# A change to a kernel

A Trainium2 kernel in Tile for eight cores. Each change is traced through the code before it is run; then its result is given, and at the end why.

## The inputs

From the reference program:

~~~python
D_MODEL = 1024
BATCH = 1
SEQ = 1024
DEPTH = 1
CHUNK = 64
Q_BLOCK = 128
SB_HEAD_DIM = 64
SB_HEADS = D_MODEL // 128
SB_WIDTH = SB_HEADS * SB_HEAD_DIM
SSM_WIDTH = D_MODEL // 2
SSM_GROUP = 16
SSM_GROUPS = SSM_WIDTH // SSM_GROUP
SSM_STATE = 64
N_MEM = 256
XA_HEADS = 4
XA_HEAD_DIM = D_MODEL // XA_HEADS
D_FF = 11 * D_MODEL // 4
CONV_WIDTH = 3
RMS_EPS = 1e-6
IN_WIDTH = 3 * SB_WIDTH + SSM_WIDTH + 2 * D_MODEL
kernel_name = "hybrid_stickbreak_s5_memxattn_convffn"
_drawn_inputs = setup_float32
def setup_float32(seed: int = 0) -> dict:
    key = jax.random.key(0)
    ks = jax.random.split(key, 32)
    L, D, G, P, C = DEPTH, D_MODEL, SSM_GROUPS, SSM_STATE, SSM_GROUP
    gain = lambda k: 1.0 + _normal(k, (L, D), 0.05)
    return {
        "x": _normal(ks[0], (BATCH, SEQ, D), 1.0),
        "mem": _normal(ks[1], (BATCH, N_MEM, D), 1.0),
        "norm_mix_pre": gain(ks[2]),
        "norm_mix_post": gain(ks[3]),
        "w_in": _normal(ks[4], (L, D, IN_WIDTH), D ** -0.5),
        "b_gate": _normal(ks[5], (L, 2 * D), 0.01),
        "ssm_a_re": -0.5 + _normal(ks[6], (L, G, P), 0.01),
        "ssm_a_im": jnp.pi * jnp.arange(P, dtype=jnp.float32)[None, None, :] + _normal(ks[7], (L, G, P), 0.01),
        "ssm_log_dt": jax.random.uniform(ks[8], (L, G), jnp.float32, math.log(1e-3), math.log(1e-1)),
        "ssm_b_re": _normal(ks[9], (L, G, P, C), (2 * C) ** -0.5),
        "ssm_b_im": _normal(ks[10], (L, G, P, C), (2 * C) ** -0.5),
        "ssm_c_re": _normal(ks[11], (L, G, C, P), (2 * P) ** -0.5),
        "ssm_c_im": _normal(ks[12], (L, G, C, P), (2 * P) ** -0.5),
        "ssm_d": _normal(ks[13], (L, SSM_WIDTH), 1.0),
        "ssm_w_glu": _normal(ks[14], (L, SSM_WIDTH, SSM_WIDTH), SSM_WIDTH ** -0.5),
        "ssm_b_glu": _normal(ks[15], (L, SSM_WIDTH), 0.01),
        "w_branch_attn": _normal(ks[16], (L, SB_WIDTH, D), SB_WIDTH ** -0.5),
        "w_branch_ssm": _normal(ks[17], (L, SSM_WIDTH, D), SSM_WIDTH ** -0.5),
        "w_out": _normal(ks[18], (L, D, D), D ** -0.5),
        "norm_xa_pre": gain(ks[19]),
        "norm_xa_post": gain(ks[20]),
        "norm_mem": gain(ks[21]),
        "xa_wq": _normal(ks[22], (L, D, D), D ** -0.5),
        "xa_wk": _normal(ks[23], (L, D, D), D ** -0.5),
        "xa_wv": _normal(ks[24], (L, D, D), D ** -0.5),
        "xa_wo": _normal(ks[25], (L, D, D), D ** -0.5),
        "norm_ffn_pre": gain(ks[26]),
        "norm_ffn_post": gain(ks[27]),
        "ffn_w_up": _normal(ks[28], (L, D, 2 * D_FF), D ** -0.5),
        "ffn_conv_w": _normal(ks[29], (L, CONV_WIDTH, 2 * D_FF), CONV_WIDTH ** -0.5),
        "ffn_conv_b": _normal(ks[30], (L, 2 * D_FF), 0.01),
        "ffn_w_down": _normal(ks[31], (L, D_FF, D), D_FF ** -0.5),
    }
def setup_float32(seed=0):
    import zlib
    import numpy as np
    out = dict(_drawn_inputs(seed))
    spreads = {}
    factors = {'b_gate': 8.0,
     'ssm_a_re': 64.0,
     'ssm_b_re': 3.708,
     'ssm_b_im': 3.676,
     'ssm_c_re': 3.647,
     'ssm_c_im': 3.682,
     'ssm_b_glu': 33.472,
     'ffn_conv_b': 7.978}
    for name, (base, spread) in spreads.items():
        noise = np.random.default_rng([zlib.crc32(name.encode()), seed]).standard_normal(out[name].shape)
        drawn = base * np.exp(spread * noise) if base else spread * noise
        out[name] = __import__('jax').numpy.asarray(drawn.astype(out[name].dtype))
    for name, factor in factors.items():
        out[name] = (out[name] * factor).astype(out[name].dtype)
    return out
def setup_inputs():
    return {k: jnp.asarray(v).astype(jnp.bfloat16) for k, v in setup_float32(0).items()}
~~~

## The kernel

This version passes the check below. Parts that the changes do not touch are left out, as marked.

~~~python
import numpy as np
import ml_dtypes
from concourse import mybir
import concourse.bass as bass
from concourse.libnrt import PhysicalAddress
from concourse.replica_groups import get_dma_mask_from_physical, logical_to_physical_core_id
AF = mybir.ActivationFunctionType
OP = mybir.AluOpType
BF = mybir.dt.bfloat16
F32 = mybir.dt.float32
AX = mybir.AxisListType
G8 = [list(range(8))]
EPS = 1e-6
MAGIC = 12582912.0
TWO_PI = 6.2831845
NT = 50 + 258
ARMS = 256
def input_shard_spec():
    a8 = ("core_a", "core_b", "hbm")
    ab = ("core_a", "core_b")
    return {
        "mem": (None, "hbm", None),
# ... lines 23 to 36 left out
def _bf16_consts():
    ident = np.eye(128, dtype=np.float32)
    kk = np.arange(128)[:, None]
    cc = np.arange(128)[None, :]
    negtri = -(kk >= cc).astype(np.float32)
    negones = -np.ones((128, 128), np.float32)
    mask = np.where(kk >= cc, -30000.0, 0.0).astype(np.float32)
    return np.concatenate([ident, negtri, negones, mask], axis=1).astype(ml_dtypes.bfloat16)
# ... lines 45 to 58 left out
def kernel(tc, ins, outs):
    nc = tc.nc
    V, A, PE, GP, SP = nc.vector, nc.scalar, nc.tensor, nc.gpsimd, nc.sync
# ... lines 62 to 64 left out
    K = 1024
    zones = {"misc": [0, 25 * K], "w": [25 * K, 84 * K], "mn": [84 * K, 116 * K],
             "work": [116 * K, 207 * K + 800], "ffn": [116 * K + 11264, 207 * K], "xr": [84 * K, 100 * K], "late": [0, 0]}
    with tc.sbuf_pool(name="S", bufs=1) as S, tc.psum_pool(name="P", bufs=1) as P:
        def T(zone, name, shape, dt=BF, at=None):
            n = 1
            for s in shape[1:]:
                n *= s
            n *= 4 if dt == F32 else 2
            n = (n + 31) // 32 * 32
            if at is None:
                at = zones[zone][0]
                zones[zone][0] += n
                assert zones[zone][0] <= zones[zone][1], (zone, name, zones[zone])
            return S.tile(list(shape), dt, name=name, offset=at)
        def MM(name="mm", shape=(128, 512), dt=F32):
            return P.tile(list(shape), dt, name=name, tag="mm", bufs=4)
        def TP(name="tp"):
            return P.tile([128, 1024], BF, name=name, tag="tp", bufs=2)
        def ACC(name="acc"):
            return P.tile([128, 512], F32, name=name, tag="acc", bufs=2)
        def mm(out, l, r, s, e):
            PE.matmul(out, l, r, start=s, stop=e)
        def fill(n, src):
            ps = ACC("warm")
            for i in range(n):
                mm(ps[:], src[:, 0:128], src[:, 0:512], True, True)
        def xchg(dst, src, rearrange=None, repeat=None, **kw):
            with tc.collective(replica_groups=G8, shared_outs=[dst[:]], sems=1) as cc:
                (r_,) = cc.sems
                if rearrange is not None:
                    n = cc.remote_dma_broadcast_einops(kw.pop("dview", dst[:]), src, remote_sem=r_, rearrange=rearrange, **kw)
                else:
                    n = cc.remote_dma_broadcast_einops(kw.pop("dview", dst[:]), src, remote_sem=r_, repeat=repeat)
                cc.wait_inc(r_, n, acquire=[dst[:]])
        cb = T("misc", "cb", [128, 512])
        ident, negtri, negones, maskm = [cb[:, i * 128:(i + 1) * 128] for i in range(4)]
        vec = T("misc", "vec", [128, 16], F32)
        vec2 = T("misc", "vec2", [128, 34], F32)
        cw = T("misc", "cw", [128, 24], F32)
        small = T("misc", "small", [128, 64], F32)
        sm2 = T("misc", "sm2", [128, 12], F32)
        negh = T("misc", "negh", [128, 8], F32)
        bhalf = T("misc", "bhalf", [128, 8], F32)
        ss = T("misc", "ss", [128, 48], F32)
        rs = T("misc", "rs", [128, 48], F32)
        sq4 = T("misc", "sq4", [128, 8], F32)
        xown = T("misc", "xown", [128, 1024])
        x1 = T("misc", "x1", [128, 1024])
        x2 = T("misc", "x2", [128, 1024])
        gB = [T("misc", f"gB{i}", [128, 1024]) for i in range(3)]
        gates = T("misc", "gates", [128, 8, 2, 128])
        yall = T("misc", "yall", [128, 4, 128])
        oall = T("misc", "oall", [128, 4, 128])
        wout = T("w", "wout", [128, 8, 1024])
        wba = T("w", "wba", [128, 4, 1024])
        wbs = T("w", "wbs", [128, 4, 1024])
        wglu = T("w", "wglu", [128, 4, 512])
        wglp = T("w", "wglp", [128, 4, 4, 128])
        wup0 = zones["w"][0]
        sp = T("w", "sp", [128, 4608])
        sps = T("w", "sps", [128, 3584])
        oT = T("w", "oT", [64, 1024])
        wdn = T("w", "wdn", [128, 3, 1024], at=wup0)
        mn0 = zones["mn"][0]
        Mall = T("mn", "Mall", [128, 8, 8, 128], at=mn0)
        Nall = T("mn", "Nall", [128, 8, 1024], at=mn0 + 16 * K)
        xin = T("mn", "xin", [128, 8, 1024])
        junk = T("mn", "junk", [128, 1024])
        junk2 = T("mn", "junk2", [128, 1024])
        cf = T("mn", "cf", [128, nC])
        ph = T("mn", "ph", [128, 4, NT], F32)
        mag = T("mn", "mag", [128, 4, 50], F32)
        braw = T("mn", "braw", [128, 2, 4, 16])
        craw = T("mn", "craw", [64, 4, 64])
        work0 = zones["work"][0]
        hT = T("work", "hT", [128, 8, 1024])
        wup = T("work", "wup", [128, 8, 704], at=work0)
        rows_g = T("work", "rows_g", [8, 128])
        rows_a = T("work", "rows_a", [8, 128])
        QT = T("work", "QT", [128, 1024])
        KT = T("work", "KT", [128, 1024])
        vsb = T("work", "vsb", [128, 8, 128])
        rows_c = T("work", "rows_c", [34, 128])
        rows_b = T("work", "rows_b", [4, 768])
        wi = T("work", "wi", [128, 8, 4, 64])
        wg = T("work", "wg", [128, 8, 2, 128])
        dtl = T("work", "dtl", [128, 4])
        memt = T("mn", "memt", [128, 1024])
        zones["late"] = [zones["work"][0], zones["work"][0] + 16 * K]
        wq = T("work", "wq", [128, 8, 256])
        wk = T("work", "wk", [128, 8, 256])
        wv = T("work", "wv", [128, 8, 256])
        wo = T("work", "wo", [128, 2, 1024])
        kT = T("work", "kTv", [128, 4, 128])
        def rowsrc(ap):
            return ap.rearrange("(r c) -> r c", c=128)
        w_in = ins["w_in"][0].rearrange("(k p) n -> p k n", p=128)
        xsrc = ins["x"][0].rearrange("(i p) n -> p i n", p=128)
        for lo, n in ((0, 1), (1, 1), (2, 2), (4, 2), (6, 2)):
            SP.dma_start(out=xin[:, lo:lo + n, :], in_=xsrc[:, lo:lo + n, :])
        A.dma_start(out=rows_a[0:4, :].rearrange("g (h p) -> g h p", h=2), in_=ins["ssm_a_re"][0].unsqueeze(1).to_broadcast([4, 2, 64]))
        A.dma_start(out=rows_a[4:8, :].rearrange("g (h p) -> g h p", h=2), in_=ins["ssm_a_im"][0].unsqueeze(1).to_broadcast([4, 2, 64]))
        A.dma_start(out=rows_g[:, :], in_=rowsrc(ins["norm_mix_pre"][0]))
        GP.dma_start(out=cb[:], in_=cb_d[:])
        GP.dma_start(out=dtl[:], in_=ins["ssm_log_dt"][0:1, :].to_broadcast([128, 4]))
        GP.dma_start(out=cf[:], in_=cf_d[:])
        GP.memset(negh[:], -0.5)
# ... lines 173 to 179 left out
        SP.dma_start(out=braw[0:64, 1], in_=ins["ssm_b_im"][0].rearrange("g p c -> p g c"))
        SP.dma_start(out=craw[:, 0:2, :], in_=ins["ssm_c_re"][0].rearrange("g c p -> (g c) p").unsqueeze(1).to_broadcast([64, 2, 64]))
        SP.dma_start(out=craw[:, 2:4, :], in_=ins["ssm_c_im"][0].rearrange("g c p -> (g c) p").unsqueeze(1).to_broadcast([64, 2, 64]))
        SP.dma_start(out=rows_c[30:34, :].rearrange("g (s c) -> g s c", c=16), in_=ins["ssm_d"][0].rearrange("(g c) -> g c", c=16).unsqueeze(1).to_broadcast([4, 8, 16]))
        SP.dma_start(out=rows_c[0:8, :], in_=rowsrc(ins["norm_xa_pre"][0]))
        SP.dma_start(out=rows_c[8:16, :], in_=rowsrc(ins["norm_mem"][0]))
        SP.dma_start(out=rows_c[16:24, :], in_=rowsrc(ins["norm_ffn_pre"][0]))
        SP.dma_start(out=memt[:], in_=ins["mem"][0])
        for w_, nm in ((wk, "xa_wk"), (wv, "xa_wv"), (wq, "xa_wq")):
            SP.dma_start(out=w_[:], in_=ins[nm][0].rearrange("(k p) n -> p k n", p=128))
        SP.dma_start(out=wo[:], in_=ins["xa_wo"][0].rearrange("(k p) n -> p k n", p=128))
        SP.dma_start(out=rows_c[24:28, :].rearrange("k (r a) -> k r a", a=16), in_=ins["ssm_b_glu"][0].rearrange("(r k a) -> k r a", k=4, a=16))
        SP.dma_start(out=rows_c[28:30, :], in_=ins["b_gate"][0].rearrange("(s n) -> s n", s=2)[:, bass.ds(pid * 128, 128)])
        for s in range(2):
            SP.dma_start(out=wg[:, :, s, :], in_=w_in[:, :, bass.ds(pid * 128 + 2048 + 1024 * s, 128)])
        for (w_, nm) in ((wglu, "ssm_w_glu"), (wbs, "w_branch_ssm"), (wba, "w_branch_attn")):
            src = ins[nm][0].rearrange("(r k a) n -> k r a n", r=8, k=4)
            for kt in range(4):
                SP.dma_start(out=w_[:, kt, :], in_=src[kt])
        for h in range(2):
            SP.dma_start(out=xown[64 * h:64 * h + 64, :], in_=ins["x"][0, bass.ds(pid * 64 + 512 * h, 64), :])
        SP.dma_start(out=wout[:], in_=ins["w_out"][0].rearrange("(k p) n -> p k n", p=128))
        for i, nm in enumerate(("norm_mix_post", "norm_xa_post", "norm_ffn_post")):
            SP.dma_start(out=gB[i][:], in_=ins[nm][0:1, :].to_broadcast([128, 1024]))
        cws = ins["ffn_conv_w"][0]
        cbs = ins["ffn_conv_b"][0].unsqueeze(0)
        for gv in range(2):
            c0 = 2816 * gv
            SP.dma_start(out=rows_b[0:3, 384 * gv:384 * gv + 352], in_=cws[:, bass.ds(pid * 352 + c0, 352)])
            SP.dma_start(out=rows_b[3:4, 384 * gv:384 * gv + 352], in_=cbs[:, bass.ds(pid * 352 + c0, 352)])
        def rstd(dst, src, eps=EPS):
            V.tensor_scalar(src, src, 1.0 / 1024, eps, OP.mult, OP.add)
            GP.tensor_tensor(dst, src, negh[:, 0:1], OP.pow)
        with tc.manual_schedule(engines={mybir.EngineType.Activation, mybir.EngineType.Pool}):
            with tc.manual_schedule(engines={mybir.EngineType.DVE}):
# ... lines 215 to 221 left out
                def sqx(E, i):
                    xi = xin[:, i, :]
                    if E is A:
                        A.activation(junk[:], xi, AF.Square, accum_out=ss[:, i:i + 1])
                    else:
                        V.tensor_tensor_reduce(junk2[:], xi, xi, 1.0, 0.0, OP.mult, OP.add, ss[:, i:i + 1])
                    GP.tensor_scalar(ss[:, i:i + 1], ss[:, i:i + 1], 1.0 / 1024, EPS, OP.mult, OP.add)
                    GP.tensor_tensor(rs[:, i:i + 1], ss[:, i:i + 1], negh[:, 0:1], OP.pow)
                def scx(i):
                    V.tensor_scalar(xin[:, i, :], xin[:, i, :], rs[:, i:i + 1], None, OP.mult)
                def xtrans(g, acts, after=()):
                    for kp in range(4):
                        tp = TP() if kp < 2 else P.tile([128, 1024], BF, name="tpm", tag="mm", bufs=4)
# ... lines 235 to 248 left out
                def qk(g):
                    ps = MM("qk")
                    for k in range(8):
                        mm(ps[:], wi[:, k, 0:2, :], hT[:, k, g * 512:(g + 1) * 512], k == 0, k == 7)
                    A.activation(QT[0:64, g * 512:(g + 1) * 512], ps[0:64, :], AF.Copy, scale=0.125)
                    V.tensor_copy(KT[0:64, g * 512:(g + 1) * 512], ps[64:128, :])
# ... lines 255 to 286 left out
                for g in range(4):
                    E = GP if g < 2 else V
# ... lines 289 to 307 left out
            PE.transpose(tp[:, 0:64], craw[:, 0:2, :].rearrange("p a b -> p (a b)"), ident[0:64, 0:64])
            PE.transpose(tp[:, 64:128], craw[:, 2:4, :].rearrange("p a b -> p (a b)"), ident[0:64, 0:64])
            V.tensor_copy(ct[:].rearrange("p a g c -> p (a g c)"), tp[:, 0:128])
            V.tensor_copy(cr[0:64], ct[0:64, 0])
# ... lines 312 to 321 left out
            def zmm(ps, c, kb, w, stop):
                q0 = (c + 1) * 512 - w
                diag = kb >= 4 * c
                mm(ps[:, 0:w], KT[:, kb * 128:(kb + 1) * 128], QT[:, q0:q0 + w], True, stop and not diag)
                if diag:
                    mm(ps[:, 0:128], ident, maskm, False, stop)
            for (c, kb) in order:
                off_, w = spo[c, kb]
                ps = MM("z")
                zmm(ps, c, kb, w, True)
                A.activation(sp[:, off_:off_ + w], ps[:, 0:w], AF.Softplus)
            A.activation(ph2[:], ph[:], AF.Sin, scale=TWO_PI)
# ... lines 334 to 361 left out
            V.tensor_copy(vsb[:, :, 0:64], ps[:].rearrange("p (i c) -> p i c", c=64))
            ups = ACC("ups")
            for s in range(8):
                for k in range(8):
                    mm(ups[:, s * 64:(s + 1) * 64], hT[:, k, s:1024:8], wi[:, k, 3, :], k == 0, k == 7)
            usb = T("work", "usb", [128, 4, 8, 16])
            V.tensor_copy(usb[:], ups[:].rearrange("p (s g c) -> p g s c", s=8, g=4))
            usT = T("work", "usT", [128, 4, 128])
            tp = TP()
            for g in range(4):
                PE.transpose(tp[:, g * 128:(g + 1) * 128], usb[:, g].rearrange("p s c -> p (s c)"), ident)
            V.tensor_copy(usT[:].rearrange("p a b -> p (a b)"), tp[:, 0:512])
            graw = T("xr", "graw", [128, 2, 1024])
            gsb = T("work", "gsb", [128, 8, 2, 128])
            for s in range(2):
                for g in range(2):
                    ps = MM("gps")
                    for k in range(8):
                        mm(ps[:], wg[:, k, s, :], hT[:, k, g * 512:(g + 1) * 512], k == 0, k == 7)
                    A.activation(graw[:, s, g * 512:(g + 1) * 512], ps[:], AF.Identity, scale=0.5, bias=bhalf[:, 4 + s:5 + s])
            bw = T("work", "bw", [128, 2, 4, 16], F32)
            ta = T("work", "ta", [128, 512], F32)
            tb = T("work", "tb", [128, 512], F32)
            V.tensor_scalar(cre1, tx[:, :, 48], -1.0, None, OP.add)
            V.tensor_copy(cim1, tx[:, :, 49])
# ... lines 387 to 399 left out
            tav = ta[:, 0:64].rearrange("p (g c) -> p g c", g=4)
            wreb = wre.unsqueeze(2).to_broadcast([128, 4, 16])
            wimb = wim.unsqueeze(2).to_broadcast([128, 4, 16])
            V.tensor_tensor(bw[:, 0], braw[:, 0], wreb, OP.mult)
            V.tensor_tensor(tav, braw[:, 1], wimb, OP.mult)
# ... lines 405 to 415 left out
            def outer2(E, a_, b_, dst, ca, ia, cb_, ib):
                tav4 = a_[:].rearrange("p (g m c) -> p g m c", g=4, m=8)
                tbv4 = b_[:].rearrange("p (g m c) -> p g m c", g=4, m=8)
                for (tv, c__, ti) in ((tav4, ca, ia), (tbv4, cb_, ib)):
                    E.tensor_tensor(tv, c__.unsqueeze(2).to_broadcast([128, 4, 8, 16]),
                                    tx[:, :, 8 * ti:8 * ti + 8].unsqueeze(3).to_broadcast([128, 4, 8, 16]), OP.mult)
                E.tensor_tensor(dst, tav4, tbv4, OP.add)
            outer2(V, ta, tb, blp[:, :, 0:8, :], bw[:, 0], 1, bw[:, 1], 2)
# ... lines 424 to 426 left out
            blT = T("work", "blT", [128, 8, 128])
            tp = TP()
            for g in range(4):
                PE.transpose(tp[:, g * 128:(g + 1) * 128], blp[:, g, 0:8, :].rearrange("p m c -> p (m c)"), ident)
                PE.transpose(tp[:, (4 + g) * 128:(5 + g) * 128], bl2[:, g].rearrange("p m c -> p (m c)"), ident)
            V.tensor_copy(blT[:].rearrange("p a b -> p (a b)"), tp[:])
            tsb = T("work", "tsb", [128, 4, 128])
            ps = MM("Tps")
            for g in range(4):
                for t in range(8):
                    mm(ps[:, g * 128 + t * 16:g * 128 + t * 16 + 16],
                       blp[:, g, 7 - t:15 - t, :].rearrange("p m c -> p (m c)"), cr[:, g, :], True, True)
            dcf = vec2[:, 30:34]
            for g in range(4):
                V.scalar_tensor_tensor(tsb[:, g, :], ident, dcf[:, g:g + 1], ps[:, g * 128:(g + 1) * 128], OP.mult, OP.add)
            vps, wps = MM("vps"), MM("wps")
            for g in range(4):
                mm(vps[:, g * 128:(g + 1) * 128], blT[:, g, :], usT[:, g, :], True, True)
                mm(wps[:, g * 128:(g + 1) * 128], blT[:, 4 + g, :], usT[:, g, :], True, True)
            za = ta[:].rearrange("p (g j) -> p g j", g=4)
            zb = tb[:].rearrange("p (g j) -> p g j", g=4)
# ... lines 448 to 452 left out
            for g in range(4):
                V.tensor_tensor_scan(zz[:, g, 1:129], r8[:, g:g + 1].to_broadcast([128, 128]), za[:, g, :], 0.0, OP.mult, OP.add)
            zc = T("work", "zc", [128, 4, 128])
            zs = T("work", "zs", [128, 4, 128])
            V.tensor_tensor(zc[:], zz[:, :, 0:128], tri[:, :, 50:178], OP.mult)
            V.tensor_tensor(zs[:], zz[:, :, 0:128], tri[:, :, 179:307], OP.mult)
            yps = MM("yps")
            for g in range(4):
                o = yps[:, g * 128:(g + 1) * 128]
                mm(o, usT[:, g, :], tsb[:, g, :], True, False)
                mm(o, zc[:, g, :], g1[:, g].rearrange("p t c -> p (t c)"), False, False)
                mm(o, zs[:, g, :], g2[:, g].rearrange("p t c -> p (t c)"), False, True)
            ysb = T("work", "ysb", [128, 512], F32)
            V.tensor_scalar(ysb[:], yps[:], 0.5, None, OP.mult)
            V.tensor_tensor(ta[:], ysb[:], ysb[:], OP.mult)
            V.tensor_scalar(ta[:], ta[:], 4 * 0.044715, 1.0, OP.mult, OP.add)
            V.tensor_tensor(ta[:], ta[:], ysb[:], OP.mult)
            mT = T("work", "mT", [128, 8, 128])
            tp = TP()
            for k in range(8):
                PE.transpose(tp[:, k * 128:(k + 1) * 128], memt[:, k * 128:(k + 1) * 128], ident)
            V.tensor_tensor(mT[:], tp[:].rearrange("p (k t) -> p k t", k=8), g_mem.unsqueeze(2).to_broadcast([128, 8, 128]), OP.mult)
            for kt in range(4):
                GP.tensor_copy(wglp[:, kt].rearrange("p k (r a) -> p k r a", a=16), wglu[:, kt, :].rearrange("p (r k a) -> p k r a", k=4, a=16))
            for gv in range(2):
                SP.dma_start(out=wup[:, :, gv * 352:gv * 352 + 352],
                             in_=ins["ffn_w_up"][0].rearrange("(k p) n -> p k n", p=128)[:, :, bass.ds(pid * 352 + 2816 * gv, 352)])
            wt = [T("xr", f"wt{i}", [128, 512]) for i in range(2)]
            yg = T("xr", "yg", [128, 8, 4, 16])
            yT = T("xr", "yT", [64, 1024])
            pat = dict(rearrange="R (k a) (S f) -> S R a k f", sizes=dict(a=16))
            gyo = tc.collective(replica_groups=G8, shared_outs=[gates[:], yall[:], oall[:]], sems=3)
            cc = gyo.__enter__()
            oTv = oT[:].rearrange("p (r h i) -> p h r i", h=2, i=64)
            for c in range(2):
                oacc = ACC("oacc")
                for n_, kb in enumerate(range(0, 4 * c + 4)):
                    off_, w = spo[c, kb]
                    ps = MM("z2")
                    zmm(ps, c, kb, w, False)
                    last = (c, kb) not in sso
                    mm(ps[:, 0:w], negtri, sp[:, off_:off_ + w], False, last)
                    if not last:
                        tl, so, sw = sso[c, kb]
                        mm(ps[:, w - sw:w], negones, tl[:, so:so + sw], False, True)
                    wtt = wt[n_ % 2]
                    A.activation(wtt[:, 0:w], ps[:, 0:w], AF.Exp)
                    mm(oacc[:, 512 - w:512], vsb[:, kb, :], wtt[:, 0:w], n_ == 0, kb == 4 * c + 3)
                    if c == 1 and n_ == 3:
                        for s in range(2):
                            A.activation(gsb[:, :, s, :].rearrange("p r (h i) -> p h r i", h=2),
                                         graw[:, s, :].rearrange("p (h r i) -> p h r i", h=2, i=64), AF.Tanh)
                        n_g = cc.remote_dma_broadcast_einops(gates[:].rearrange("p r s i -> p r (s i)"), gsb[:].rearrange("p r s i -> p (r s i)"),
                                                             remote_sem=cc.sems[0], rearrange="R p (S f) -> S p R f")
                    if c == 1 and n_ == 5:
                        A.activation(tb[:], ta[:], AF.Tanh, scale=2 * 0.7978845608028654)
                        for g in range(4):
                            gsl_ = slice(g * 128, (g + 1) * 128)
                            V.scalar_tensor_tensor(yg[:, :, g, :], tb[:, gsl_].rearrange("p (t c) -> p t c", t=8), 1.0,
                                                   ysb[:, gsl_].rearrange("p (t c) -> p t c", t=8), OP.add, OP.mult)
                        tp = TP()
                        for q in range(4):
                            PE.transpose(tp[:, q * 128:(q + 1) * 128], yg[:, 2 * q:2 * q + 2].rearrange("p t g c -> p (t g c)"), ident)
                        yv = yT[:].rearrange("p (r h j q t) -> p h t q r j", h=2, j=8, q=4, t=2)
                        for t_ in range(2):
                            for h in range(2):
                                V.tensor_copy(yv[:, h, t_], tp[t_ * 64:t_ * 64 + 64, 0:512].rearrange("p (q h r j) -> p h q r j", q=4, h=2, j=8)[:, h])
                        n_y = cc.remote_dma_broadcast_einops(yall[:].rearrange_multi_partition("(r a) k f -> r a k f", a=16), yT[:], remote_sem=cc.sems[1], **pat)
                V.tensor_copy(oTv[:, c], oacc[0:64, :].rearrange("p (r i) -> p r i", i=64))
            n_o = cc.remote_dma_broadcast_einops(oall[:].rearrange_multi_partition("(r a) k f -> r a k f", a=16), oT[:], remote_sem=cc.sems[2], **pat)
            cc.wait_inc(cc.sems[1], n_y, acquire=[yall[:]])
            cc.wait_inc(cc.sems[0], n_g, acquire=[gates[:]])
            cc.wait_inc(cc.sems[2], n_o, acquire=[oall[:]])
            gyo.__exit__(None, None, None)
            wqT = T("xr", "wqT", [128, 2, 8, 128])
            for e in range(2):
                tp = TP()
                for k in range(8):
                    PE.transpose(tp[:, k * 128:(k + 1) * 128], wq[:, k, e * 128:(e + 1) * 128], ident)
                V.tensor_copy(wqT[:, e].rearrange("p k d -> p (k d)"), tp[:])
            def kv(i, w_):
                ps = MM("kv")
                for e in range(2):
                    o = ps[:, e * 128:(e + 1) * 128]
                    for k in range(8):
                        mm(o, w_[:, k, e * 128:(e + 1) * 128], mT[:, k, :], k == 0, k == 7)
                V.tensor_copy(kT[:, 2 * i:2 * i + 2].rearrange("p a b -> p (a b)"), ps[:, 0:256])
            kv(0, wk)
            msl = T("work", "msl", [128, 8, 128])
            nsl = T("work", "nsl", [128, 1024])
            V.tensor_scalar(small[:, 52:60], g_xa, 1.0 / 16, None, OP.mult)
            for h in range(2):
                ps = MM("msl")
                for k4 in range(4):
                    k = 4 * h + k4
                    o = ps[:, k4 * 128:(k4 + 1) * 128]
                    mm(o, wqT[:, 0, k, :], kT[:, 0, :], True, False)
                    mm(o, wqT[:, 1, k, :], kT[:, 1, :], False, True)
                V.tensor_tensor(msl[:, 4 * h:4 * h + 4, :], ps[:].rearrange("p (k t) -> p k t", k=4),
                                small[:, 52 + 4 * h:56 + 4 * h].unsqueeze(2).to_broadcast([128, 4, 128]), OP.mult)
            mn_cc = tc.collective(replica_groups=G8, shared_outs=[Mall[:], Nall[:]], sems=2)
            cc_mn = mn_cc.__enter__()
            n_m = cc_mn.remote_dma_broadcast_einops(Mall[:].rearrange("p r k m -> p r (k m)"), msl[:].rearrange("p k m -> p (k m)"), remote_sem=cc_mn.sems[0], repeat="R p f -> S p R f")
            SP.dma_start(out=wdn[:, 0:2, :], in_=ins["ffn_w_down"][0, 0:256].rearrange("(k p) n -> p k n", p=128))
            SP.dma_start(out=wdn[0:96, 2, :], in_=ins["ffn_w_down"][0, 256:352])
            tp = TP()
            for b in range(6):
                PE.transpose(tp[:, 4 * b:4 * b + 4], rows_b[:, b * 128:(b + 1) * 128], ident[0:4, 0:4])
            V.tensor_copy(cw[:], tp[:, 0:24])
            fz = "ffn"
            th = T(fz, "th", [128, 4, 128])
            yh = T(fz, "yh", [128, 4, 128])
            osm = T(fz, "osm", [128, 4, 128])
            mgs = T(fz, "mgs", [128, 8, 128])
            mga = T(fz, "mga", [128, 8, 128])
            V.tensor_scalar(yh[:], yall[:], 0.5, None, OP.mult)
            gps_ = MM("glu")
            for b in range(4):
                for kt in range(4):
                    mm(gps_[:, b * 128:(b + 1) * 128], wglp[:, kt, b, :], yall[:, kt, :], kt == 0, kt == 3)
            kv(1, wv)
            for h in range(2):
                ps = MM("nsl")
                mm(ps[:], kT[:, 2, :], wo[:, 0, h * 512:(h + 1) * 512], True, False)
                mm(ps[:], kT[:, 3, :], wo[:, 1, h * 512:(h + 1) * 512], False, True)
                V.tensor_copy(nsl[:, h * 512:(h + 1) * 512], ps[:])
            n_n = cc_mn.remote_dma_broadcast_einops(Nall[:], nsl[:], remote_sem=cc_mn.sems[1], repeat="R p f -> S p R f")
            for b in range(4):
                A.activation(th[:, b, :], gps_[:, b * 128:(b + 1) * 128], AF.Tanh, scale=0.5, bias=bhalf[:, b:b + 1])
            for k in range(8):
                A.activation(wup[:, k, :], wup[:, k, :], AF.Copy, scale=g_ffn[:, k:k + 1])
            V.scalar_tensor_tensor(osm[:].rearrange("p a b -> p (a b)"), th[:].rearrange("p a b -> p (a b)"), 1.0,
                                   yh[:].rearrange("p a b -> p (a b)"), OP.add, OP.mult)
            for (w_, src, dst, s) in ((wbs, osm, mgs, 1), (wba, oall, mga, 0)):
                for h in range(2):
                    ps = MM("br")
                    for b in range(4):
                        for kt in range(4):
                            mm(ps[:, b * 128:(b + 1) * 128], w_[:, kt, (4 * h + b) * 128:(4 * h + b + 1) * 128],
                               src[:, kt, :], kt == 0, kt == 3)
                    sl = slice(4 * h, 4 * h + 4)
                    V.scalar_tensor_tensor(dst[:, sl, :], gates[:, sl, s, :], 1.0, ps[:].rearrange("p (b t) -> p b t", b=4), OP.add, OP.mult)
                    if s == 0:
                        V.tensor_tensor(mga[:, sl, :], mga[:, sl, :], mgs[:, sl, :], OP.add)
            jk = [T(fz, f"jk{i}", [128, 512]) for i in range(2)]
            gf = [T(fz, f"gf{i}", [128, 512]) for i in range(2)]
            def half(t, h):
                return t[:, h * 512:(h + 1) * 512]
            def tree_a(s4, t2, rows, eps):
                V.tensor_tensor(t2[rows, 0:1], s4[rows, 0:1], s4[rows, 1:2], OP.add)
                V.tensor_scalar(t2[rows, 1:2], s4[rows, 2:3], t2[rows, 0:1], eps, OP.add, OP.add)
            def tree_b(last, t2, rows, dst):
                GP.tensor_scalar(last, last, t2[rows, 1:2], None, OP.add)
                GP.tensor_tensor(dst, last, negh[rows, 0:1], OP.pow)
# ... lines 607 to 619 left out
            ALL = slice(0, 128)
            def presq(xn, si, E):
                s4, t2 = ss[:, si:si + 4], ss[:, si + 4:si + 6]
                A.activation(jk[0][:], half(xn, 0), AF.Square, scale=1.0 / 32, accum_out=s4[:, 0:1])
                if E is A:
                    A.activation(jk[1][:], half(xn, 1), AF.Square, scale=1.0 / 32, accum_out=s4[:, 1:2])
                else:
                    V.tensor_tensor_reduce(jk[1][:], half(xn, 1), half(xn, 1), 1.0 / 1024, 0.0, OP.mult, OP.add, s4[:, 1:2])
                V.tensor_scalar(t2[:, 1:2], s4[:, 0:1], EPS, None, OP.add)
                tree_b(s4[:, 1:2], t2, ALL, rs[:, si:si + 1])
                return rs[:, si:si + 1]
            macc = [MM("macc") for q in range(4)]
            for q in range(4):
                for k in range(8):
                    mm(macc[q][:, 0:256], mga[:, k, :], wout[:, k, q * 256:(q + 1) * 256], k == 0, k == 7)
            fill(7, mga[:].rearrange("p k t -> p (k t)"))
            post(macc, xown, gB[0], x1, 10, eps=4 * EPS)
            h2T = T(fz, "h2T", [128, 8, 128])
            tp = TP()
            for k in range(8):
                PE.transpose(tp[:, k * 128:(k + 1) * 128], x1[:, k * 128:(k + 1) * 128], ident)
                if k == 3:
                    A.activation(h2T[:, 0:4, :].rearrange("p k t -> p (k t)"), tp[:, 0:512], AF.Copy)
            V.tensor_copy(h2T[:, 4:8, :].rearrange("p k t -> p (k t)"), tp[:, 512:1024])
            rs2 = presq(x1, 16, A)
            cc_mn.wait_inc(cc_mn.sems[0], n_m, acquire=[Mall[:]])
            pexp = T(fz, "pexp", [128, 8, 128])
            pT = T(fz, "pT", [128, 8, 128])
            nmx, nb, sm = sm2[:, 0:4], sm2[:, 4:8], sm2[:, 8:12]
            for hh_ in range(2):
                ps = MM("sc")
                for k in range(8):
                    mm(ps[:], h2T[:, k, :], Mall[:, 4 * hh_:4 * hh_ + 4, k, :], k == 0, k == 7)
                hs = slice(2 * hh_, 2 * hh_ + 2)
                V.tensor_reduce(nmx[:, hs], ps[:].rearrange("p (h m) -> p h m", h=2), AX.X, OP.max, negate=True)
                V.tensor_scalar(nb[:, hs], nmx[:, hs], rs2, None, OP.mult)
                for q in range(2):
                    hd = 2 * hh_ + q
                    A.activation(pexp[:, 2 * hd:2 * hd + 2, :].rearrange("p a b -> p (a b)"), ps[:, q * 256:(q + 1) * 256], AF.Exp,
                                 bias=nb[:, hd:hd + 1], scale=rs2, accum_out=sm[:, hd:hd + 1])
                V.reciprocal(sm[:, hs], sm[:, hs])
                for q in range(2):
                    hd = 2 * hh_ + q
                    pv = pexp[:, 2 * hd:2 * hd + 2, :].rearrange("p a b -> p (a b)")
                    V.tensor_scalar(pv, pv, sm[:, hd:hd + 1], None, OP.mult)
                tp = TP()
                for b in range(4):
                    PE.transpose(tp[:, b * 128:(b + 1) * 128], pexp[:, 4 * hh_ + b, :], ident)
                V.tensor_copy(pT[:, 4 * hh_:4 * hh_ + 4, :].rearrange("p a b -> p (a b)"), tp[:, 0:512])
            cc_mn.wait_inc(cc_mn.sems[1], n_n, acquire=[Nall[:]])
            mn_cc.__exit__(None, None, None)
            xacc = [MM("xacc") for q in range(4)]
            for q in range(4):
                for k in range(8):
                    mm(xacc[q][:, 0:256], pT[:, k, :], Nall[:, k, q * 256:(q + 1) * 256], k == 0, k == 7)
            fill(14, pT[:].rearrange("p k t -> p (k t)"))
            post(xacc, x1, gB[1], x2, 22)
            rs3 = presq(x2, 28, V)
            h3h = T(fz, "h3h", [128, 1024])
            h3T = [T(fz, f"h3T{j}", [128, 2, 128]) for j in range(4)]
            h3a = [T(fz, f"h3a{j}", [128, 8, 2, 128]) for j in range(4)]
            for h in range(2):
                V.tensor_scalar(half(h3h, h), half(x2, h), rs3, None, OP.mult)
                tp = TP()
                for k in range(4 * h, 4 * h + 4):
                    PE.transpose(tp[:, (k % 4) * 128:(k % 4 + 1) * 128], h3h[:, k * 128:(k + 1) * 128], ident)
                for j in range(2):
                    if h == 0:
# ... lines 688 to 690 left out
            fill(6, h3h[:])
            with tc.collective(replica_groups=G8, shared_outs=[h3a[j][:] for j in range(4)], sems=4) as cc:
                ns = []
                for j in range(4):
                    ns.append(cc.remote_dma_broadcast_einops(h3a[j][:].rearrange("p r e t -> p r (e t)"), h3T[j][:].rearrange("p e t -> p (e t)"),
                                                             remote_sem=cc.sems[j], repeat="R p f -> S p R f"))
                for j in range(4):
                    cc.wait_inc(cc.sems[j], ns[j], acquire=[h3a[j][:]])
            rowsb = [128, 128, 96]
            U = [T(fz, f"U{b}", [128, 1026]) for b in range(6)]
# ... lines 701 to 704 left out
            for b in range(6):
                A.activation(U[b][:, 0:2], ident[:, 0:2], AF.Copy, scale=0.0)
            A.activation(sm2[:, 0:1], U[0][:, 0:1], AF.Gelu_apprx_tanh)
            og = T("ffn", "og", [128, 8, 1024], at=mn0)
            for r in range(8):
                A.activation(og[:, r, :], gB[0][:], AF.Copy, scale=0.0)
            bo = [0, 1, 2, 3, 4, 5]
            def wcol(b):
                gv, j = divmod(b, 3)
                return gv * 352 + j * 128, rowsb[j]
            for h in range(2):
                pss = {}
                if h == 0:
                    for n_, b in enumerate(bo):
                        pss[b] = (MM("up") if n_ < 4 else ACC("upa"))[:]
                    for k in range(8):
                        for b in bo:
                            c0, m = wcol(b)
                            mm(pss[b][0:m, :], wup[:, k, c0:c0 + m], h3a[k // 2][:, :, k % 2, 0:64], k == 0, k == 7)
                for n_, b in enumerate(bo):
                    c0, m = wcol(b)
                    gv, j = divmod(b, 3)
                    if h == 1:
                        pss[b] = (P.tile([128, 512], F32, name="upt", tag="tp", bufs=2) if n_ < 2 else MM("up"))[:]
# ... lines 729 to 731 left out
                    def wc(t):
                        return cw[0:m, 4 * b + t:4 * b + t + 1]
# ... lines 734 to 747 left out
            with tc.manual_schedule(engines={mybir.EngineType.DVE, mybir.EngineType.PE}):
                fin = og[:, 0, :]
                PIECES = [[(0, 4), (4, 4)], [(0, 6), (6, 2)]]
# ... lines 751 to 753 left out
                def down(h, q, lo, n):
                    for b4 in range(lo, lo + n):
                        b = PIECES[h][q][0] + b4
                        ps = ACC("dn") if h == 1 or b < 2 else P.tile([128, 512], F32, name="dnt", tag="tp", bufs=2) if b < 4 else MM("dn")
                        for j in range(3):
                            m = rowsb[j]
                            mm(ps[:], wdn[0:m, j, b * 128:(b + 1) * 128], act[0:m, j, 512 * h:512 * h + 512], j == 0, j == 2)
                        dst = part[h][q][:, :, b4, :]
                        pv = ps[:].rearrange("p (s i) -> p s i", i=64)
                        A.activation(dst, pv, AF.Copy)
                def send(cc, h, q):
                    return cc.remote_dma_broadcast_einops(recv[h][q][:].rearrange("p r b i -> p r (b i)"), part[h][q][:].rearrange("p s b i -> p (s b i)"),
                                                          remote_sem=cc.sems[2 * h + q], rearrange="R p (S f) -> S p R f")
                fa = {}
                def presum(h, q):
                    V.tensor_tensor(recv[h][q][:, 0:4], recv[h][q][:, 0:4], recv[h][q][:, 4:8], OP.add)
                def psum(h, q, n8=(4,) * 4):
                    rows = slice(64 * h, 64 * h + 64)
                    b0, n = PIECES[h][q]
                    for b4 in range(n):
                        b = b0 + b4
                        if b % 2 == 0:
                            fa[h, b // 2] = MM("facc")
                        for r in range(n8[b4]):
                            mm(fa[h, b // 2][rows, (b % 2) * 128:(b % 2) * 128 + 128], recv[h][q][:, r, b4, :], ident, r == 0, r == n8[b4] - 1)
                def quarter(h, q):
                    rows = slice(64 * h, 64 * h + 64)
                    hh, o = divmod(q, 2)
                    si = 34 + 6 * h
                    A.activation(jk[hh][rows, o * 256:o * 256 + 256], fa[h, q][rows, 0:256], AF.Square, scale=1.0 / 32, accum_out=ss[rows, si + q:si + q + 1])
                    if q == 3:
                        s4, t2 = ss[:, si:si + 4], ss[:, si + 4:si + 6]
                        tree_a(s4, t2, rows, EPS)
                        tree_b(s4[rows, 3:4], t2, rows, rs[rows, si:si + 1])
                    V.tensor_tensor(gf[hh][rows, o * 256:o * 256 + 256], fa[h, q][rows, 0:256], gB[2][rows, q * 256:(q + 1) * 256], OP.mult)
                def final(h):
                    rows = slice(64 * h, 64 * h + 64)
                    r_ = rs[rows, 34 + 6 * h:35 + 6 * h]
                    lo, hi = slice(0, 512), slice(512, 1024)
                    V.scalar_tensor_tensor(fin[rows, lo], gf[0][rows, :], r_, x2[rows, lo], OP.mult, OP.add)
                    A.activation(gf[1][rows, :], gf[1][rows, :], AF.Copy, scale=r_)
                    V.tensor_tensor(fin[rows, hi], gf[1][rows, :], x2[rows, hi], OP.add)
                def chip_phys(arm, r):
                    base = arm.logical - arm.logical % 8
                    return logical_to_physical_core_id(base + r, arm.node_id_4) % 128
                def p2p(cc, h):
                    rows = slice(64 * h, 64 * h + 64)
                    for arm in tc.SwitchCoreId([mybir.EngineType.Pool], n=ARMS):
# ... lines 802 to 809 left out
                        if me == 0:
                            for c in range(2):
                                cc.wait_inc(cc.sems[4 + 2 * h + c], total, acquire=[og[rows, 1:8, 512 * c:512 * c + 512]])
                def store(h, c):
                    cs = slice(512 * c, 512 * c + 512)
                    SP.dma_start(out=outs[0][0, 512 * h:512 * h + 512, cs].rearrange("(r p) n -> p r n", p=64), in_=og[64 * h:64 * h + 64, :, cs])
                with tc.collective(replica_groups=G8, shared_outs=[recv[h][q][:] for h in range(2) for q in range(2)] + [og[:]], sems=8) as cc:
                    ns = {}
                    def wait(h, q):
                        cc.wait_inc(cc.sems[2 * h + q], ns[h, q], acquire=[recv[h][q][:]])
                    down(0, 0, 0, 4)
                    ns[0, 0] = send(cc, 0, 0)
# ... lines 822 to 858 left out
~~~

## The check

Each version is built for the chip and then run in the instruction-level simulator with its race detector on. The run must end, and the outputs must be finite and agree with the reference within bounds. A version can fail by a data race, a semaphore race, a deadlock, NaN or inf, wrong values, a read of memory that it has not written, or a refusal by the build. The simulator fills memory that was never written with NaN and refuses most reads of bytes that still belong to an earlier tile. Tile gives a tile its slot at its first write; tiles of one tag take their slots in the order in which the code first writes them, while other ready work may be reordered; a deadlock over slots is found when the kernel is built.

## Change 1, to the kernel above

~~~diff
--- before.py
+++ after.py
@@ -147,6 +147,7 @@
         vsb = T("work", "vsb", [128, 8, 128])
         rows_c = T("work", "rows_c", [34, 128])
         rows_b = T("work", "rows_b", [4, 768])
+        wi_at = zones["work"][0]
         wi = T("work", "wi", [128, 8, 4, 64])
         wg = T("work", "wg", [128, 8, 2, 128])
         dtl = T("work", "dtl", [128, 4])
@@ -371,7 +372,7 @@
             for g in range(4):
                 PE.transpose(tp[:, g * 128:(g + 1) * 128], usb[:, g].rearrange("p s c -> p (s c)"), ident)
             V.tensor_copy(usT[:].rearrange("p a b -> p (a b)"), tp[:, 0:512])
-            graw = T("xr", "graw", [128, 2, 1024])
+            graw = T("mn", "graw", [128, 2, 1024], at=mn0 + 16 * K)
             gsb = T("work", "gsb", [128, 8, 2, 128])
             for s in range(2):
                 for g in range(2):
@@ -477,11 +478,48 @@
             for gv in range(2):
                 SP.dma_start(out=wup[:, :, gv * 352:gv * 352 + 352],
                              in_=ins["ffn_w_up"][0].rearrange("(k p) n -> p k n", p=128)[:, :, bass.ds(pid * 352 + 2816 * gv, 352)])
-            wt = [T("xr", f"wt{i}", [128, 512]) for i in range(2)]
-            yg = T("xr", "yg", [128, 8, 4, 16])
-            yT = T("xr", "yT", [64, 1024])
+            wt = [T("mn", f"wt{i}", [128, 512]) for i in range(2)]
+            yg = T("mn", "yg", [128, 8, 4, 16])
+            yT = T("work", "yT", [64, 1024], at=wi_at)
             pat = dict(rearrange="R (k a) (S f) -> S R a k f", sizes=dict(a=16))
-            gyo = tc.collective(replica_groups=G8, shared_outs=[gates[:], yall[:], oall[:]], sems=3)
+            wqT = T("misc", "wqT", [128, 2, 8, 128])
+            msl = T("work", "msl", [128, 8, 128])
+            nsl = T("work", "nsl", [128, 1024])
+            V.tensor_scalar(small[:, 52:60], g_xa, 1.0 / 16, None, OP.mult)
+            def wqt(e):
+                tp = TP()
+                for k in range(8):
+                    PE.transpose(tp[:, k * 128:(k + 1) * 128], wq[:, k, e * 128:(e + 1) * 128], ident)
+                V.tensor_copy(wqT[:, e].rearrange("p k d -> p (k d)"), tp[:])
+            def kv(i, w_):
+                ps = MM("kv")
+                for e in range(2):
+                    o = ps[:, e * 128:(e + 1) * 128]
+                    for k in range(8):
+                        mm(o, w_[:, k, e * 128:(e + 1) * 128], mT[:, k, :], k == 0, k == 7)
+                V.tensor_copy(kT[:, 2 * i:2 * i + 2].rearrange("p a b -> p (a b)"), ps[:, 0:256])
+            def msl_half(h):
+                ps = MM("msl")
+                for k4 in range(4):
+                    k = 4 * h + k4
+                    o = ps[:, k4 * 128:(k4 + 1) * 128]
+                    mm(o, wqT[:, 0, k, :], kT[:, 0, :], True, False)
+                    mm(o, wqT[:, 1, k, :], kT[:, 1, :], False, True)
+                V.tensor_tensor(msl[:, 4 * h:4 * h + 4, :], ps[:].rearrange("p (k t) -> p k t", k=4),
+                                small[:, 52 + 4 * h:56 + 4 * h].unsqueeze(2).to_broadcast([128, 4, 128]), OP.mult)
+            def nsl_half(h):
+                ps = MM("nsl")
+                mm(ps[:], kT[:, 2, :], wo[:, 0, h * 512:(h + 1) * 512], True, False)
+                mm(ps[:], kT[:, 3, :], wo[:, 1, h * 512:(h + 1) * 512], False, True)
+                V.tensor_copy(nsl[:, h * 512:(h + 1) * 512], ps[:])
+            n_mn = {}
+            def m_send():
+                n_mn[0] = cc.remote_dma_broadcast_einops(Mall[:].rearrange("p r k m -> p r (k m)"), msl[:].rearrange("p k m -> p (k m)"), remote_sem=cc.sems[3], repeat="R p f -> S p R f")
+            def n_send():
+                n_mn[1] = cc_n.remote_dma_broadcast_einops(Nall[:], nsl[:], remote_sem=cc_n.sems[0], repeat="R p f -> S p R f")
+            side = {(0, 0): [(wqt, 0)], (0, 1): [(wqt, 1)], (0, 2): [(kv, 0, wk)], (1, 0): [(msl_half, 0)], (1, 1): [(msl_half, 1), (m_send,)],
+                    (1, 4): [(kv, 1, wv)], (1, 6): [(nsl_half, 0)], (1, 7): [(nsl_half, 1)]}
+            gyo = tc.collective(replica_groups=G8, shared_outs=[gates[:], yall[:], oall[:], Mall[:]], sems=4)
             cc = gyo.__enter__()
             oTv = oT[:].rearrange("p (r h i) -> p h r i", h=2, i=64)
             for c in range(2):
@@ -498,6 +536,8 @@
                     wtt = wt[n_ % 2]
                     A.activation(wtt[:, 0:w], ps[:, 0:w], AF.Exp)
                     mm(oacc[:, 512 - w:512], vsb[:, kb, :], wtt[:, 0:w], n_ == 0, kb == 4 * c + 3)
+                    for f, *a in side.get((c, n_), ()):
+                        f(*a)
                     if c == 1 and n_ == 3:
                         for s in range(2):
                             A.activation(gsb[:, :, s, :].rearrange("p r (h i) -> p h r i", h=2),
@@ -523,36 +563,11 @@
             cc.wait_inc(cc.sems[1], n_y, acquire=[yall[:]])
             cc.wait_inc(cc.sems[0], n_g, acquire=[gates[:]])
             cc.wait_inc(cc.sems[2], n_o, acquire=[oall[:]])
+            cc.wait_inc(cc.sems[3], n_mn[0], acquire=[Mall[:]])
             gyo.__exit__(None, None, None)
-            wqT = T("xr", "wqT", [128, 2, 8, 128])
-            for e in range(2):
-                tp = TP()
-                for k in range(8):
-                    PE.transpose(tp[:, k * 128:(k + 1) * 128], wq[:, k, e * 128:(e + 1) * 128], ident)
-                V.tensor_copy(wqT[:, e].rearrange("p k d -> p (k d)"), tp[:])
-            def kv(i, w_):
-                ps = MM("kv")
-                for e in range(2):
-                    o = ps[:, e * 128:(e + 1) * 128]
-                    for k in range(8):
-                        mm(o, w_[:, k, e * 128:(e + 1) * 128], mT[:, k, :], k == 0, k == 7)
-                V.tensor_copy(kT[:, 2 * i:2 * i + 2].rearrange("p a b -> p (a b)"), ps[:, 0:256])
-            kv(0, wk)
-            msl = T("work", "msl", [128, 8, 128])
-            nsl = T("work", "nsl", [128, 1024])
-            V.tensor_scalar(small[:, 52:60], g_xa, 1.0 / 16, None, OP.mult)
-            for h in range(2):
-                ps = MM("msl")
-                for k4 in range(4):
-                    k = 4 * h + k4
-                    o = ps[:, k4 * 128:(k4 + 1) * 128]
-                    mm(o, wqT[:, 0, k, :], kT[:, 0, :], True, False)
-                    mm(o, wqT[:, 1, k, :], kT[:, 1, :], False, True)
-                V.tensor_tensor(msl[:, 4 * h:4 * h + 4, :], ps[:].rearrange("p (k t) -> p k t", k=4),
-                                small[:, 52 + 4 * h:56 + 4 * h].unsqueeze(2).to_broadcast([128, 4, 128]), OP.mult)
-            mn_cc = tc.collective(replica_groups=G8, shared_outs=[Mall[:], Nall[:]], sems=2)
-            cc_mn = mn_cc.__enter__()
-            n_m = cc_mn.remote_dma_broadcast_einops(Mall[:].rearrange("p r k m -> p r (k m)"), msl[:].rearrange("p k m -> p (k m)"), remote_sem=cc_mn.sems[0], repeat="R p f -> S p R f")
+            mn_cc = tc.collective(replica_groups=G8, shared_outs=[Nall[:]], sems=1)
+            cc_n = mn_cc.__enter__()
+            n_send()
             SP.dma_start(out=wdn[:, 0:2, :], in_=ins["ffn_w_down"][0, 0:256].rearrange("(k p) n -> p k n", p=128))
             SP.dma_start(out=wdn[0:96, 2, :], in_=ins["ffn_w_down"][0, 256:352])
             tp = TP()
@@ -570,13 +585,6 @@
             for b in range(4):
                 for kt in range(4):
                     mm(gps_[:, b * 128:(b + 1) * 128], wglp[:, kt, b, :], yall[:, kt, :], kt == 0, kt == 3)
-            kv(1, wv)
-            for h in range(2):
-                ps = MM("nsl")
-                mm(ps[:], kT[:, 2, :], wo[:, 0, h * 512:(h + 1) * 512], True, False)
-                mm(ps[:], kT[:, 3, :], wo[:, 1, h * 512:(h + 1) * 512], False, True)
-                V.tensor_copy(nsl[:, h * 512:(h + 1) * 512], ps[:])
-            n_n = cc_mn.remote_dma_broadcast_einops(Nall[:], nsl[:], remote_sem=cc_mn.sems[1], repeat="R p f -> S p R f")
             for b in range(4):
                 A.activation(th[:, b, :], gps_[:, b * 128:(b + 1) * 128], AF.Tanh, scale=0.5, bias=bhalf[:, b:b + 1])
             for k in range(8):
@@ -642,7 +650,6 @@
                     A.activation(h2T[:, 0:4, :].rearrange("p k t -> p (k t)"), tp[:, 0:512], AF.Copy)
             V.tensor_copy(h2T[:, 4:8, :].rearrange("p k t -> p (k t)"), tp[:, 512:1024])
             rs2 = presq(x1, 16, A)
-            cc_mn.wait_inc(cc_mn.sems[0], n_m, acquire=[Mall[:]])
             pexp = T(fz, "pexp", [128, 8, 128])
             pT = T(fz, "pT", [128, 8, 128])
             nmx, nb, sm = sm2[:, 0:4], sm2[:, 4:8], sm2[:, 8:12]
@@ -666,7 +673,7 @@
                 for b in range(4):
                     PE.transpose(tp[:, b * 128:(b + 1) * 128], pexp[:, 4 * hh_ + b, :], ident)
                 V.tensor_copy(pT[:, 4 * hh_:4 * hh_ + 4, :].rearrange("p a b -> p (a b)"), tp[:, 0:512])
-            cc_mn.wait_inc(cc_mn.sems[1], n_n, acquire=[Nall[:]])
+            cc_n.wait_inc(cc_n.sems[0], n_mn[1], acquire=[Nall[:]])
             mn_cc.__exit__(None, None, None)
             xacc = [MM("xacc") for q in range(4)]
             for q in range(4):
~~~

### Trace

1. The hunks in order.
- `wi_at` records the work-zone address of `wi`.
- `graw` moves from "xr" to `at=mn0 + 16 * K`.
- `wt`, `yg` move from "xr" to the end of "mn"; `yT` goes to `wi_at`; `wqT` moves to "misc".
- `msl`, `nsl`, the `small[:, 52:60]` scaling and the memory matmuls move ahead of or into the attention loop, through `side`, with tags tp and mm.
- `gyo` gains `Mall` and a fourth semaphore; its wait is added before the exit.
- The second collective shrinks to `Nall` with one semaphore. The old M send, M wait, `kv(1, wv)` and `nsl` blocks are removed.

2. Space in "misc", in bytes. `cb` 1024, `vec` 64, `vec2` 160, `cw` 96, `small` 256, `sm2` 64, `negh` and `bhalf` 32 each, `ss` and `rs` 192 each, `sq4` 32 make 2144. `xown`, `x1`, `x2` bring 8288; three `gB` 14432; `gates` 18528; `yall` and `oall` 20576. `wqT` is 2·8·128·2 = 4096, giving 24672 against 25600. It fits by 928, unless an omitted line places more in that zone.

3. Space in "mn", 32768 bytes. `xin` 16384, `junk` and `junk2` 4096, `ph` 4·308·4 = 4928, `mag` 800, `braw` 256, `craw` 512, `memt` 2048 make 29024 plus `cf`. The new `wt` pair is 2048 and `yg` 1024, so `cf` may take 672, or nC up to 336. The definition of `nC` is left out. A `cf` of NT = 308 columns would pad to 640 and give 32736, which fits by 32; this remains open, not proven.

4. Does `graw` cover something live? It is 2·1024·2 = 4096 bytes at 100K, which is exactly `junk` and `junk2`. The printed uses of those are output scratch in `sqx`, write-only and before the `hT` transposes that feed `graw`. Their bytes pass to `graw` under the tracker. `graw` ends at 104K, where `cf` begins, so `cf`, `ph` and `braw` are untouched. Its last reader is the Tanh at (1,3). No printed reader of `junk` follows.

5. Can `yT` overwrite weights still needed? `wi` is 8·4·64·2 = 4096 bytes per partition and `yT` takes the first 2048. The printed reads of `wi` are in `qk` and in the `ups` matmuls with `wi[:, k, 3, :]`; `ups` feeds `usb`, `usT`, `yps`, `ysb`, `ta`, `tb`, `yg`, then `yT`. Thus the `ups` reads precede by data, and Tile's dependency on the overlapped tile covers the rest. `wi_at` is 16384+256+256+2048·3+256+1536 = 24832 above `work0`; `wup` covers only 11264 and "late" only 16384, so neither collides. Later ffn tiles reuse this region after the send, whose read of `yT` is a tracked access.

6. Is `Mall` open to peers while its bytes are used locally? `Mall` is 16384 bytes at 84K to 100K, over `xin` and the old "xr" tiles. Every printed "xr" tile has moved: `graw`, `wt`, `yg`, `yT`, `wqT`. `wt` matters most: if it had stayed, it would be written throughout the loop while `gyo` is already open. Now `wt` and `yg` sit above 104K, in the future `Nall` range. `xin` is consumed by `scx` and the transposes before `QT` is complete. The printed code leaves only finished readers under `Mall`.

7. Is `Nall` safe? Its range 100K to 116K covers `graw`, `wt`, `yg`, `memt`. `mn_cc.__enter__()` comes after `gyo.__exit__`, after the last `wt` reader at (1,7). The readiness handshake for `shared_outs=[Nall[:]]` therefore depends on releases earlier in the code, the same relation `Mall` and `Nall` had before to "xr" and "mn" tiles. No later printed line reads an overlaid mn tile.

8. Run `side` by hand. (0,0) and (0,1): `wqt(0)`, `wqt(1)` fill both `e` of `wqT`. (0,2): `kv(0, wk)` writes `kT[:, 0:2]`. c = 0 has n_ 0 to 3, so all three keys are met. (1,0): `msl_half(0)` writes k 0..3. (1,1): `msl_half(1)` writes k 4..7, then `m_send`. (1,4): `kv(1, wv)` writes `kT[:, 2:4]`. (1,6) and (1,7): both halves of `nsl`; c = 1 has n_ 0 to 7. Each key occurs once. `mT`, `wq`, `wk`, `wv`, `wo` are written above the loop. `m_send` finds `cc` bound by `gyo.__enter__()`, and `n_send` finds `cc_n` bound on the line above it.

9. Could `small[:, 52:60]` be overwritten between its new place and its reads? The lines from there to `msl_half(1)` are printed and none writes `small`. The definition of `g_xa` is left out; it is a slice-like operand beside `g_mem`, which is already used earlier.

10. PSUM groups. `kv` uses columns 0:128 and then 128:256 of one bank. The second start clears the bits of the first, but that group already ended at k = 7. The Trainium skill's PSUM page says `first_mm` clears bits and not data, so the finished sum stays. `msl_half` has four two-matmul groups in succession, likewise; `wqt` transposes do not accumulate. All helper PSUM is evacuated by `V`, which may read PSUM, into bf16 SBUF.

11. Slots. Tag mm has four. Around (0,2) the first writes go z2(0,1), z2(0,2), kv, z2(0,3). z2 is released by its Exp, in ACT program order; kv by a `V.tensor_copy` that needs no later tile. At (1,7) the order is z2 then nsl, also drained by V. Tag tp sees the `mT` tile, two `wqt` tiles, then the `yg` tile at (1,5), each drained by V. `oacc` is in acc and no helper takes acc. No cycle forms.

12. Semaphores. `gyo` now uses 0 for gates, 1 for y, 2 for o, 3 for M, each with one send and one wait on its own returned count. `n_mn[0]` is set at (1,1), before the wait. The removed `cc_mn.wait_inc` for `Mall` is replaced before `gyo.__exit__`, ahead of the `Mall` matmuls. `Nall` has semaphore 0 of the new collective, waited on before `xacc`. No reference to `n_m`, `n_n` or `cc_mn` remains in the printed lines.

13. Could the early M send hang? It depends on `msl` locally and on peers opening `gyo`. Their opening depends on `xin` and earlier users of the shared bytes, never on a remote arrival of this collective. Each core sends all four before its first `wait_inc`, so no core waits while owing data.

14. Names: `for f, *a in side.get(...)` binds `f` and `a` in the kernel. `ps` and `tp` are local inside the helpers, so `ps[:, 0:w]` and the `tp` at (1,5) are unaffected. The printed later lines use neither `f` nor `a`.

15. Weighing. No fault followed to an end. The open risk is the build's zone assert for "mn", decided by the unseen `nC`, with "misc" next. The riskiest access is the remote write to `Mall` during the loop, closed by moving `graw`, `wt` and `yg` to "mn", `yT` to `wi_at` and `wqT` to "misc". The forecast is a pass.

Verdict before the run: it passes the check (chance of passing: 80 in 100).

### Result

The version passed the check.

## Why change 1 passed

A near version deadlocked:

~~~text
concourse.bass_interp.DeadlockException: Deadlock detected!
Tile Nall_130 (needed by I-844, InstRemoteDMABroadcastHostgenTriggerAnt from kernel.py::523) is waiting for a slot of tag 'offset=102400 bytes=16384 bufs=1 align_bytes=32' of pool 'S' (bufs=1); live tiles on the bytes of that tag's free slots: graw_643.
Tile wdn_128 (needed by I-1036, InstDMACopy from kernel.py::567) is waiting for a slot of tag 'offset=66560 bytes=6144 bufs=1 align_bytes=32' of pool 'S' (bufs=1); live tiles on the bytes of that tag's free slots: sp_125.
[cut]
~~~

From that version to this one (the hunks that bear on the fault; one other is left out):

~~~diff
--- before.py
+++ after.py
@@ -517,8 +517,8 @@
                 n_mn[0] = cc.remote_dma_broadcast_einops(Mall[:].rearrange("p r k m -> p r (k m)"), msl[:].rearrange("p k m -> p (k m)"), remote_sem=cc.sems[3], repeat="R p f -> S p R f")
             def n_send():
-                n_mn[1] = cc.remote_dma_broadcast_einops(Nall[:], nsl[:], remote_sem=cc.sems[4], repeat="R p f -> S p R f")
+                n_mn[1] = cc_n.remote_dma_broadcast_einops(Nall[:], nsl[:], remote_sem=cc_n.sems[0], repeat="R p f -> S p R f")
             side = {(0, 0): [(wqt, 0)], (0, 1): [(wqt, 1)], (0, 2): [(kv, 0, wk)], (1, 0): [(msl_half, 0)], (1, 1): [(msl_half, 1), (m_send,)],
                     (1, 4): [(kv, 1, wv)], (1, 6): [(nsl_half, 0)], (1, 7): [(nsl_half, 1)]}
-            gyo = tc.collective(replica_groups=G8, shared_outs=[gates[:], yall[:], oall[:], Mall[:], Nall[:]], sems=5)
+            gyo = tc.collective(replica_groups=G8, shared_outs=[gates[:], yall[:], oall[:], Mall[:]], sems=4)
             cc = gyo.__enter__()
             oTv = oT[:].rearrange("p (r h i) -> p h r i", h=2, i=64)
@@ -561,8 +561,12 @@
                 V.tensor_copy(oTv[:, c], oacc[0:64, :].rearrange("p (r i) -> p r i", i=64))
             n_o = cc.remote_dma_broadcast_einops(oall[:].rearrange_multi_partition("(r a) k f -> r a k f", a=16), oT[:], remote_sem=cc.sems[2], **pat)
-            n_send()
             cc.wait_inc(cc.sems[1], n_y, acquire=[yall[:]])
             cc.wait_inc(cc.sems[0], n_g, acquire=[gates[:]])
             cc.wait_inc(cc.sems[2], n_o, acquire=[oall[:]])
+            cc.wait_inc(cc.sems[3], n_mn[0], acquire=[Mall[:]])
+            gyo.__exit__(None, None, None)
+            mn_cc = tc.collective(replica_groups=G8, shared_outs=[Nall[:]], sems=1)
+            cc_n = mn_cc.__enter__()
+            n_send()
             SP.dma_start(out=wdn[:, 0:2, :], in_=ins["ffn_w_down"][0, 0:256].rearrange("(k p) n -> p k n", p=128))
             SP.dma_start(out=wdn[0:96, 2, :], in_=ins["ffn_w_down"][0, 256:352])
@@ -671,6 +674,6 @@
                     PE.transpose(tp[:, b * 128:(b + 1) * 128], pexp[:, 4 * hh_ + b, :], ident)
                 V.tensor_copy(pT[:, 4 * hh_:4 * hh_ + 4, :].rearrange("p a b -> p (a b)"), tp[:, 0:512])
-            cc.wait_inc(cc.sems[4], n_mn[1], acquire=[Nall[:]])
-            gyo.__exit__(None, None, None)
+            cc_n.wait_inc(cc_n.sems[0], n_mn[1], acquire=[Nall[:]])
+            mn_cc.__exit__(None, None, None)
             xacc = [MM("xacc") for q in range(4)]
             for q in range(4):
~~~

The tightest place is the 16 KiB that `Nall` shares with tiles still in use. `Nall` lies at `mn0 + 16 * K`, which is 102400 bytes. The change puts `graw` at that address and places `wt` and `yg` within the same 16384 bytes. `graw` is read by the Tanh at c = 1, n_ = 3, and `wt` is written and read through n_ = 7.

The near version listed `Nall[:]` in `gyo`, entered before the loop. Its message says `Nall_130` needs the slot at offset 102400 for I-844, a broadcast trigger, while `graw_643` is live. The message places I-844 at line 523, and by the first hunk's header line 523 of the near version is `cc = gyo.__enter__()`. So I-844 belongs to the entry of `gyo`: it asks for bytes whose last reader comes later in the code. The message also has `wdn_128` waiting on `sp_125`, which the loop still reads; likely this follows from the first. The rest is cut, so the full cycle is not shown. Tile found it while building, so no program existed.

This version opens `shared_outs=[Nall[:]], sems=1` after `gyo.__exit__(None, None, None)`, behind every reader of `graw`, `wt` and `yg`. `Mall` may stay in the early collective because the printed "xr" tiles all left 84K to 100K. The rule, from the check's text and the message, is that a tile needs its bytes free before its first write.

On a chip. No chip run of this version is shown, and a pass in the simulator leaves that open.

The trace in hindsight. Step 7 decided it: `mn_cc.__enter__()` comes after the readers of the overlaid bytes. Step 6 closes the matching risk for `Mall`. Step 15 ranked `Mall` riskiest, whereas the near version broke on `Nall`.

Step 13 has the code order of the sends right, but reasons falsely in "before its first `wait_inc`, so no core waits": by default `wait_inc` executes nothing and holds no engine; later accesses of the acquired buffers wait. Its finding of no hang stands.

The sums recount: 24672 of 25600 in "misc", 29024 plus `cf` in "mn", `wi_at` 24832 above `work0`. Step 3 left `nC` open and step 2 depended on left-out lines; the result shows both zones fit. Steps 4 and 9 also rested partly on unprinted lines.

To carry over. When a shared buffer is opened earlier by a collective, list every tile used on its bytes before the buffer itself is read and check that each one's last access precedes that collective's entry. If one does not and cannot be reordered ahead of that entry, as with `graw` under `Nall`, moving only the send is not enough.
